# A change to a kernel

A Trainium2 kernel in raw Bass. Each change is traced through the code before it is run; then its result is given, and at the end why.

## The inputs

From the reference program:

~~~python
D_MODEL = 1024
BATCH = 1
SEQ = 512
DEPTH = 2
CHUNK = 64
N_MIXERS = 2
N_MLSTM = (DEPTH + 1) // 2
N_DIFF = DEPTH // 2
M_HEADS = 4
M_DK = D_MODEL // M_HEADS
M_DV = D_MODEL // M_HEADS
M_CONV = 4
M_IN_COLS = 2 * M_HEADS * M_DK + 2 * M_HEADS * M_DV + 2 * M_HEADS
D_HEADS = 8
D_HD = D_MODEL // (2 * D_HEADS)
D_VD = 2 * D_HD
D_IN_COLS = 3 * D_HEADS * D_VD
Q_BLOCK = 128
REL_BUCKETS = 32
REL_MAX_DIST = 128
D_FF = 2816
FFN_CONV = 3
LN_EPS = 1e-5
DEEPNORM_ALPHA = (2.0 * DEPTH) ** 0.25
DEEPNORM_BETA = (8.0 * DEPTH) ** -0.25
CTX_LEN = 256
GRID_W = 64
HEAD_DIM = 64
N_HEADS = D_MODEL // HEAD_DIM
CONV_CH = D_MODEL // 2
FOURIER_CH = D_MODEL // 2
FOURIER_GROUP = 64
CONV_WIDTH = 3
WIN_ROWS = 8
WIN_COLS = 16
D_FF_2 = 4 * D_MODEL
N_MOD = 6
EPS = 1e-6
_drawn_inputs = setup_inputs
def setup_inputs(seed=0):
    out = dict(first_inputs(seed))
    for name, value in second_inputs(seed + 1).items():
        if name != "x":
            out[name + "_2"] = value
    return out
def setup_inputs(seed=0):
    import zlib
    import numpy as np
    out = dict(_drawn_inputs(seed))
    spreads = {}
    factors = {'m_conv_b': 8.0,
     'm_norm_g': 8.0,
     'd_norm_g': 8.0,
     'f_conv_b': 5.436,
     'ctx_2': 24.464,
     'norm_mix_g_2': 5.683,
     'norm_mlp_g_2': 37.688,
     'na_q_g_2': 200.0,
     'na_k_g_2': 200.0,
     'na_rpb_2': 200.0,
     'c_ctx_2': 8.0,
     'na_w_qkv_2': 8.0,
     'na_w_out_2': 8.0}
    for name, (base, spread) in spreads.items():
        noise = np.random.default_rng([zlib.crc32(name.encode()), seed]).standard_normal(out[name].shape)
        drawn = base * np.exp(spread * noise) if base else spread * noise
        out[name] = __import__('jax').numpy.asarray(drawn.astype(out[name].dtype))
    for name, factor in factors.items():
        out[name] = (out[name] * factor).astype(out[name].dtype)
    return out
~~~

## The kernel

This version passes the check below. Parts that the changes do not touch are left out, as marked.

~~~python
from contextlib import ExitStack
import numpy as np
import concourse.bass as bass
from concourse import mybir
F32 = mybir.dt.float32
F32R = mybir.dt.float32r
ALU = mybir.AluOpType
ACT = mybir.ActivationFunctionType
AX = mybir.AxisListType.X
ds = bass.ds
P = 128
D = 1024
KT = D // P
T = 512
C = 256
TC = T + C
FF = 2816
FT = FF // P
MLP_GROUPS = 4
ALPHA = 4.0 ** 0.25
LAMBDA_INIT = 0.8 - 0.6 * float(np.exp(-0.3))
MH, DK = 4, 256
DH, DHD = 8, 64
NH, NHD = 16, 64
GRID = 64
ROWS = T // GRID
WIN = 16
MASKED = -1e30
NA_KEY0 = (0, 64, 192, 256)
NA_STRIP0 = (128, 64, 64, 0)
NA_MASK = (0, 1, 1, 2)
NA_VTILES = (0, 64, 128, 192, 256, 320, 384)
def plan():
    phases, j0, kinds, adas = [], 0, {}, [16]
    def add(kind, n, layer, src, fill, nk=KT, ctx=False, ada=None, **more):
        nonlocal j0
        phases.append(dict(kind=kind, n=n, layer=layer, src=src, fill=fill, nk=nk, ctx=ctx, ada=ada,
                           j0=j0, seen=kinds.get(kind, 0), **more))
        j0 += n
        kinds[kind] = kinds.get(kind, 0) + n
        if ada is not None:
            assert ada == adas[-1]
            adas.append(ada + n)
# ... lines 44 to 47 left out
    def ffn(layer, u_fill, h_fill, ada):
        for g in range(3):
            tiles = min(KT, FT - g * KT)
            up_ada, down_ada = ada[2 * g:2 * g + 2]
            add("up", 2 * tiles, layer, "u", u_fill, ada=up_ada, group=g)
            add("down", KT, layer, "h", h_fill, nk=tiles, ada=down_ada, group=g, last=g == 2, gate=5)
            h_fill += tiles
        return h_fill
# ... lines 56 to 59 left out
    h = ffn(1, 24, h, (140, 156, 164, None, 180, None))
    add("ab", 16, 2, "u", 32, ctx=True)
    add("res2", 8, 2, "o", 16, ctx=True, gate=2)
    def mlp(layer, u_fill, h_fill, ctx):
        for g in range(MLP_GROUPS):
            add("mlp_up", KT, layer, "u", u_fill, ctx=ctx, group=g)
            add("down", KT, layer, "h", h_fill, ctx=ctx, group=g, last=g == 3, gate=5)
            h_fill += KT
        return h_fill
    h = mlp(2, 40, h, True)
    add("na_q", 8, 3, "u", 48)
    add("na_k", 8, 3, "u", 48, ctx=True)
    add("na_v", 8, 3, "u", 48, ctx=True)
    add("res2", 8, 3, "o", 24, gate=2)
    mlp(3, 56, h, False)
    assert adas[-1] == NADA
    return phases, j0
NADA = 4 * 48
PHASES, NJ = plan()
def columns():
    at, n = {}, 0
    for name, width in (("bada", 2 * NADA), ("ln_g", 4 * KT), ("ln_b", 4 * KT),
                        ("mconv_w", 16 * 4), ("mconv_b", 16), ("mnorm_g", KT), ("dnorm_g", KT),
                        ("fconv_w", 2 * 3 * 2 * FT), ("fconv_b", 2 * 2 * FT), ("rms_g", 4 * KT),
                        ("abconv_w", 3 * 4), ("qg", 1), ("kg", 1), ("gate_b", 1), ("eps5", 1), ("eps6", 1)):
        at[name] = (n, n + width)
        n += width
    return at, n
COL, NPRM = columns()
def ada_width(a):
    return 2 if 96 <= a < 164 else 1
def flat(ap):
    return ap.rearrange("p a n -> p (a n)")
class Steps:
    def __init__(self, engine, semaphore):
        self.engine, self.semaphore, self.count, self.offset = engine, semaphore, 0, 0
    def link(self, instruction):
        instruction.then_inc(self.semaphore, 1)
        self.count += 1
        self.engine.wait_ge(self.semaphore, self.offset + self.count)
    def enter(self, i, per):
        self.start, self.per, self.offset = self.count, per, i * per
    def leave(self, rounds):
        assert self.count - self.start == self.per, (self.count - self.start, self.per)
        self.count, self.offset = self.start + rounds * self.per, 0
def at_least(engine, semaphore, value):
    if not (isinstance(value, int) and value <= 0):
        engine.wait_ge(semaphore, value)
def is_first(i):
    return isinstance(i, int) and i == 0
# ... lines 110 to 125 left out
def build(nc, a, out):
    with ExitStack() as stack:
        sem_made = {}
        def S(name):
            if name not in sem_made:
                sem_made[name] = stack.enter_context(nc.semaphore(name))
            return sem_made[name]
        KB = 1024
        base = (nc.sbuf_base + 511) // 512 * 512
        A_X = base
        A_CT = A_X + 16 * KB
        A_B = A_CT + 8 * KB
        A_Y = A_B + 48 * KB
        A_U = A_Y + 24 * KB
        A_W = A_U + 48 * KB
        A_RAW = A_W + 32 * KB
        A_ADA = A_RAW + 8 * KB
        A_T = A_ADA + 8 * KB
        A_C = A_T + 6 * KB
        def at(name, shape, offset, dtype=F32):
            return nc.alloc_sbuf_tensor_at(name, [P] + shape, dtype, offset=offset)
        XT = at("XT", [KT, T], A_X)
        CT = at("CT", [KT, C], A_CT)
        Hh = at("Hh", [KT, TC], A_B, F32R)
        Hl = at("Hl", [KT, TC], A_B + 24 * KB, F32R)
        TG = at("TG", [2, T], A_Y + 16 * KB)
# ... lines 152 to 154 left out
        ZS = at("ZS", [TC], A_U)
        WH = at("WH", [4, KT, P], A_W, F32R)
        WL = at("WL", [4, KT, P], A_W + 16 * KB, F32R)
        RAW = at("RAW", [2, KT, P], A_RAW)
        ADA = at("ADA", [2, D], A_ADA)
        ADA0 = at("ADA0", [8, D], A_B + 16 * KB)
        CB = at("CB", [2, D], A_CT)
        TT = at("TT", [2, TC], A_T)
        RS = at("RS", [TC], A_T)
        UF = at("UF", [KT, TC], A_Y)
        SQ = at("SQ", [KT, T], A_B)
        OH = at("OH", [KT, T], A_B, F32R)
        OL = at("OL", [KT, T], A_B + 16 * KB, F32R)
        o = A_C
        IDENT = at("IDENT", [P], o); o += 512
        MEAN = at("MEAN", [P], o); o += 512
        HALF = at("HALF", [P], o); o += 512
        TRI = at("TRI", [P], o); o += 512
        PRM = at("PRM", [NPRM], o); o += (4 * NPRM + 31) // 32 * 32
        MOD = at("MOD", [NADA, 2], o); o += 8 * NADA
        AD = at("AD", [4, 2], o); o += 32
        G2 = at("G2", [KT, 2], o); o += 64
        B2 = at("B2", [KT, 2], o); o += 64
        GATE = at("GATE", [KT, 2], o); o += 64
        COLS = at("COLS", [32], o); o += 128
        FLOOR = at("FLOOR", [16], o); o += 64
        SS = at("SS", [32], o); o += 128
        RSC = at("RSC", [32], o); o += 128
        SM = at("SM", [64], o); o += 256
        assert o <= nc.sbuf_usable_end, (o, nc.sbuf_usable_end)
        QK = at("QK", [16, T], A_B)
        VX = at("VX", [4, MH, DK + 2], A_B + 32 * KB)
        OS = at("OS", [KT, T], A_B + 49 * KB)
        GW = at("GW", [KT, P], A_B)
        GWh = at("GWh", [KT, P], A_B + 4 * KB, F32R)
        GWl = at("GWl", [KT, P], A_B + 8 * KB, F32R)
        GR = at("GR", [8, T], A_B + 32 * KB)
        GM = at("GM", [3, T], A_B + 65 * KB)
        SEL = nc.alloc_sbuf_tensor_at("SEL", [4, 4, P], F32, offset=A_U + 40 * KB)
        HN = at("HN", [4, D], A_U)
        WT = at("WT", [4, T], A_U + 16 * KB)
        PT = at("PT", [2, 4, T], A_U + 24 * KB)
        QD = at("QD", [16, T], A_B)
        VD = at("VD", [4, D], A_B + 32 * KB)
        STRIP = at("STRIP", [2, T], A_Y)
        DLAM = at("DLAM", [4 * DHD], A_Y + 4 * KB)
        DTMP = at("DTMP", [4 * DHD], A_Y + 5 * KB)
        ZD = at("ZD", [3, 2, T], A_U + 32 * KB)
        PD = at("PD", [2, T], A_U + 24 * KB)
        PTD = at("PTD", [2, T], A_U + 28 * KB)
        AXT = at("AXT", [TC], A_T)
        PRODW = T + C + 3
        APR = at("APR", [PRODW], A_Y + 12 * KB)
        ACV = at("ACV", [PRODW], A_Y + 16 * KB)
        FTT = at("FTT", [4, TC], A_Y)
        OH2 = at("OH2", [KT, TC], A_B, F32R)
        OL2 = at("OL2", [KT, TC], A_B + 24 * KB, F32R)
        FG = at("FG", [6, 4, 2 * P], A_U)
        DCS = at("DCS", [2 * P], A_ADA)
        DX = at("DX", [2, 4, T], A_U + 25 * KB)
        DC = at("DC", [2, 2, C], A_U + 41 * KB)
        QN = at("QN", [KT, T], A_CT)
        VN = at("VN", [9, D], A_B + 8 * KB)
        KN = at("KN", [KT, TC], A_B + 44 * KB)
        ON = at("ON", [4, D], A_U)
        ZN = at("ZN", [3, T], A_U + 40 * KB)
        PN = at("PN", [2, T], A_U + 20 * KB)
        PTN = at("PTN", [2, T], A_U + 24 * KB)
# ... lines 223 to 226 left out
        NST = at("NST", [2, 384], A_U + 28 * KB)
        NBM = at("NBM", [2, 3, 256], A_U + 31 * KB)
        NMK = at("NMK", [3, 256], A_U + 37 * KB)
        NSQ = at("NSQ", [TC], A_B + 68 * KB)
        NRS = at("NRS", [2, TC], A_ADA)
        BANK = [stack.enter_context(nc.psum_tensor(f"bank{b}", [P, T], F32)) for b in range(2)]
        JUNK = stack.enter_context(nc.psum_tensor("junk", [P, 2 * T], F32))
        BANK += [JUNK[:, 0:T], JUNK[:, T:2 * T]]
        BANK += [stack.enter_context(nc.psum_tensor(f"bank{b}", [P, T], F32)) for b in range(4, 8)]
        def banks_of(p):
            return (0, 1, 4, 7) if p["layer"] < 2 else (0, 1)
        def bank_of(p, u):
            b = banks_of(p)
            return BANK[b[u % len(b)]]
        def prm(name, i=0, n=1):
            c = COL[name][0]
            return PRM[:, ds(c + i, n)]
        block = stack.enter_context(nc.Block())
        phases, njobs = PHASES, NJ
        E_READY = {"u": "u_ready", "h": "h_ready", "o": "o_ready"}
        def gate_of(tile, w=0):
            return GATE[:, ds(tile, 1), w:w + 1].rearrange("p a b -> p (a b)")
        def peeled(p):
            return p["j0"] == 0 or (p["seen"] == 0 and p["kind"] in ("v", "up", "na_k", "na_v", "res"))
        def first(p, kind, layer):
            return p["kind"] == kind and p["layer"] == layer and not (p.get("group") or 0)
        NA_J_END = next((p["j0"] for p in PHASES if first(p, "res2", 3)))
# ... lines 254 to 270 left out
        def norm_after(p):
            if p["kind"] == "res" or (p["kind"] == "down" and p["last"] and p["layer"] < 2):
                return "ln", 2 * p["layer"] + (p["kind"] == "down"), False
            if p["kind"] == "res2":
                return "rms", 2 * (p["layer"] - 2) + 1, p["layer"] == 2
            if p["kind"] == "down" and p["last"] and p["layer"] == 2:
                return "rms", 2, True
            return None
        D_J_END = next(p["j0"] for p in PHASES if first(p, "res", 1))
        F_J_END = next(p["j0"] for p in PHASES if first(p, "res2", 2))
        @block.sync
        def _(sp):
            sp.dma_start(CB[:, 0], a["cb"][0]).then_inc(S("cb_land"), 16)
            def load_raw(j, s):
                at_least(sp, S("lo_done"), j - 1)
                sp.dma_start(RAW[:, s], a["wst"][ds(j, 1)].rearrange("a p k n -> (a p) k n"))\
                    .then_inc(S(f"raw_land{s}"), 16)
            def load_ada(j, s):
                at_least(sp, S("ada_done"), j - 1)
                sp.dma_start(ADA[:, s], a["ast"][ds(j, 1)].rearrange("a p n -> (a p) n")).then_inc(S(f"ada_land{s}"), 16)
            for j in range(16):
                at_least(sp, S("ada_done"), j - 7)
                sp.dma_start(ADA0[:, j % 8], a["ast"][j]).then_inc(S(f"ada_begin{j % 8}"), 16)
                if j == 1:
                    sp.dma_start(PRM[:], a["prm"]).then_inc(S("prm_land"), 16)
                if j == 3:
                    sp.dma_start(GW[:], a["gw"]).then_inc(S("gw_land"), 16)
                if j == 7:
                    sp.dma_start(XT[:], a["xt"]).then_inc(S("x_land"), 16)
                if j in (10, 12):
                    load_raw(j // 2 - 5, j // 2 - 5)
            for dst, name in ((IDENT, "ident"), (MEAN, "mean"), (HALF, "half"), (TRI, "tri")):
                sp.dma_start(dst[:], a[name]).then_inc(S("const_land"), 16)
            pending = None
            for n, p in enumerate(phases):
                def body(i, p=p, ada_before=None):
                    for u in range(4):
                        if not (p["j0"] == 0 and is_first(i) and u < 2):
                            load_raw(i * 4 + (p["j0"] + u), u % 2)
                        if ada_before is not None:
                            load_ada(ada_before + u, u % 2)
                        elif not is_first(i) and p["ada"] is not None:
                            load_ada(i * 4 + (p["ada"] - 4 + u), u % 2)
# ... lines 314 to 324 left out
        def norm_pool(pool, p):
            idx = 2 * p["layer"] + (p["kind"] == "down")
            for t in range(KT):
                if idx == 3:
                    pool.wait_ge(S("x_sq0"), t + 1)
                else:
                    pool.wait_ge(S("uf_done"), 8 * UFILL[idx] + t + 1)
                ins = pool.tensor_scalar(XT[:, t], XT[:, t], prm("ln_g", 8 * idx + t), prm("ln_b", 8 * idx + t),
                                         ALU.mult, ALU.add)
                ins.then_inc(S("x_done"), 1)
        UFILL = {0: 1, 1: 2, 2: 3, 3: None}
        @block.gpsimd
        def _(pool):
            def lo(j, s4, s2):
                pool.wait_ge(S("hi_done"), j + 1)
                pool.tensor_tensor(WL[:, s4], RAW[:, s2], WH[:, s4].bitcast(F32), ALU.subtract)\
                    .then_inc(S("lo_done"), 1)
# ... lines 342 to 364 left out
                def body(i, p=p):
                    for u in range(4):
                        lo(i * 4 + (p["j0"] + u), u, u % 2)
# ... lines 368 to 377 left out
        def ffn_gelu(act, j, half):
            act.wait_ge(S("bank_read"), j + 1)
            act.activation(TG[:, half], TG[:, half], ACT.Gelu).then_inc(S("gelu_done"), 1)
        def ffn_hi(act, tile, pair, half):
            act.wait_ge(S("ffn_prod"), pair + 1)
            act.activation(flat(Hh[:, ds(tile, 1), 0:T]), TA2[:, half], ACT.Copy).then_inc(S("h_hi"), 1)
        def ffn_prod(dve, pair, half):
            dve.wait_ge(S("gelu_done"), pair + 1)
            dve.tensor_tensor(TA2[:, half], TA2[:, half], TG[:, half], ALU.mult).then_inc(S("ffn_prod"), 1)
        def ffn_lo(dve, tile, pair, half):
            dve.wait_ge(S("h_hi"), pair + 1)
            dve.tensor_tensor(flat(Hl[:, ds(tile, 1), 0:T]), TA2[:, half], flat(Hh[:, ds(tile, 1), 0:T]).bitcast(F32),
                              ALU.subtract).then_inc(S("h_ready"), 1)
        def ffn_conv(p, i, u):
            c0, b0 = COL["fconv_w"][0] + 3 * 2 * FT * p["layer"], COL["fconv_b"][0] + 2 * FT * p["layer"]
            tile = 8 * p["group"] + u // 2 + FT * (u % 2)
            return lambda tap: PRM[:, ds(i * 6 + (c0 + 3 * tile + tap), 1)], PRM[:, ds(i * 2 + (b0 + tile), 1)]
        def mlstm_squares(act, h):
            for i in range(4):
                act.wait_ge(S("m_h"), 4 * h + i + 1)
                at_least(act, S("act_ss"), 4 * h + i - 1)
                act.activation(TT[:, i % 2, 0:DK], HN[:, i, h * DK:(h + 1) * DK], ACT.Square,
                               accum_out=SS[:, 4 * h + i:4 * h + i + 1]).then_inc(S("act_ss"), 1)
        def load_strip(act, h):
            act.dma_start(STRIP[:, h % 2], a["strip"][h]).then_inc(S(f"strip_land{h % 2}"), 16)
        def load_nstrip(act, h):
            act.dma_start(NST[:, h % 2], a["nstrip"][h]).then_inc(S(f"nstrip_land{h % 2}"), 16)
        def diff_exp(act, it):
            n_keys = P * (it % 4 + 1)
            act.wait_ge(S("d_max"), it + 1)
            for c in range(2):
                m, q = 8 + 4 * (it % 2) + c, 16 + 4 * (it % 2) + c
                act.activation(ZD[:, it % 3, c, 0:n_keys], ZD[:, it % 3, c, 0:n_keys], ACT.Exp, bias=SM[:, m:m + 1],
                               accum_out=SM[:, q:q + 1]).then_inc(S("d_exp"), 1)
        def diff_square(act, it):
            h, b = divmod(it, 4)
            act.wait_ge(S("d_av"), it + 1)
            at_least(act, S("d_sq"), it - 1)
            act.activation(ON[:, b, h * P:(h + 1) * P], BANK[6 + it % 2][:, 0:P], ACT.Copy)
            act.activation(TT[:, it % 2, 0:P], BANK[6 + it % 2][:, 0:P], ACT.Square,
                           accum_out=SS[:, 8 * b + h:8 * b + h + 1]).then_inc(S("d_sq"), 1)
        def head_norm_act(act, i, u, s0):
            src, w = (KN, TC) if s0 else (QN, T)
            step = i * 4 + (s0 + u)
            at_least(act, S("n_ms"), step)
            act.activation(NSQ[:, 0:w], flat(src[:, ds(i * 4 + u, 1), 0:w]), ACT.Square).then_inc(S("n_sq"), 1)
            act.wait_ge(S("n_ms"), step + 1)
            at_least(act, S("n_scaled"), step - 1)
            ins = act.activation(NRS[:, u % 2, 0:T], BANK[4][:], ACT.Sqrt, bias=prm("eps6"))
            if s0:
                ins = act.activation(NRS[:, u % 2, T:TC], BANK[7][:, 256:512], ACT.Sqrt, bias=prm("eps6"))
            ins.then_inc(S("n_root"), 1)
# ... lines 430 to 435 left out
            def split_hi(t):
                if t == 1:
                    act.wait_ge(S("n_scaled"), 2 * KT)
                if t >= 2:
                    act.wait_ge(S("n_score"), 8 * (t - 1))
                act.activation(QNh[t % 2][:], QN[:, t], ACT.Copy)
                act.activation(KNh[:, t % 2], KN[:, t], ACT.Copy).then_inc(S("n_hi"), 1)
# ... lines 443 to 445 left out
            def context_scores(it):
                act.wait_ge(S("n_score"), it + 1)
                if it >= 3:
                    act.wait_ge(S("n_exp"), it - 2)
                act.activation(ZN[:, it % 3, 256:512], BANK[2 + it % 2][:, 0:C], ACT.Copy).then_inc(S("n_zc"), 1)
            def numerators(it):
                act.wait_ge(S("n_max"), it + 1)
                if it >= 2:
                    act.wait_ge(S("n_turned"), it - 1)
                act.activation(PN[:, it % 2], ZN[:, it % 3], ACT.Exp, bias=SM[:, 8 + it % 2:9 + it % 2],
                               accum_out=SM[:, 16 + it % 2:17 + it % 2]).then_inc(S("n_exp"), 1)
# ... lines 457 to 480 left out
        def after_act(act, p, ln_act, rms_act, steps):
            what = norm_after(p)
            is_last = p is phases[-1]
            if what is None:
                return
            if what[0] == "ln":
                ln_act(p, what[1])
                if what[1] == 3 and not is_last:
                    rms_act(0, True)
            elif not is_last:
                rms_act(what[1], what[2])
        @block.scalar
        def _(act):
            steps = Steps(act, S("act_step"))
            def round_hi(j, u):
                at_least(act, S("pe_job"), j - 3)
                act.wait_ge(S(f"raw_land{u % 2}"), j // 2 * 16 + 16)
                act.activation(WH[:, u], RAW[:, u % 2], ACT.Copy).then_inc(S("hi_done"), 1)
            def round_next(i, p, u):
                c = p["j0"] + u + 3
                if isinstance(i, int):
                    j = 4 * i + c
                    if j < njobs:
                        round_hi(j, j % 4)
                    return
                act.wait_ge(S("pe_job"), i * 4 + (c - 3))
                act.wait_ge(S(f"raw_land{c % 2}"), i * 32 + (c // 2 * 16 + 16))
                act.activation(WH[:, c % 4], RAW[:, c % 2], ACT.Copy).then_inc(S("hi_done"), 1)
# ... lines 509 to 524 left out
            def ln_act(p, idx):
# ... lines 526 to 530 left out
                for t in range(KT):
                    act.wait_ge(S("centred"), 8 * k + t + 1)
                    act.activation(SQ[:, t], XT[:, t], ACT.Square).then_inc(S("squared"), 1)
                act.wait_ge(S("var_sum"), k + 1)
                act.activation(RS[:, 0:T], BANK[6][:], ACT.Sqrt, bias=prm("eps5")).then_inc(S("std_done"), 1)
# ... lines 536 to 640 left out
            for n, p in enumerate(phases):
# ... lines 642 to 720 left out
                def body(i, p=p):
                    for u in range(4):
                        round_next(i, p, u)
                        epilogue(i, p, u)
# ... lines 725 to 733 left out
                after_act(act, p, ln_act, rms_act, steps)
        def turn_out(pe, src, count, ready, done, banks, free):
            for t in range(KT):
                if t >= len(banks):
                    pe.wait_ge(S(free), t - len(banks) + 1)
                for b in range(4):
                    pe.wait_ge(S(ready), count(t, b))
                    mm = pe.transpose(BANK[banks[t % len(banks)]][:, b * P:(b + 1) * P], src[:, b, t * P:(t + 1) * P], IDENT[:])
                mm.then_inc(S(done), 1)
        def mlstm_pe(pe):
# ... lines 744 to 746 left out
            def av(h):
                for i in range(4):
                    n = 4 * h + i
                    pe.wait_ge(S("m_pt"), n + 1)
                    if n >= 2:
                        pe.wait_ge(S("m_h"), n - 1)
                    for s in range(i + 1):
                        mm = pe.matmul(BANK[4 + i % 2][:, 0:DK + 1], PT[:, h % 2, s, (i - s) * P:(i - s + 1) * P],
                                       VX[:, s, h, 0:DK + 1], start=s == 0, stop=s == i)
                    mm.then_inc(S("m_av"), 1)
            for h in range(MH):
# ... lines 758 to 761 left out
                else:
                    pe.wait_ge(S("sel_land"), 16)
                pe.matmul(BANK[6 + h % 2][:], SEL[0:4, h], GM[0:4, 0], start=True, stop=True).then_inc(S("m_mb"), 1)
                for s in range(4):
                    if h >= 1:
# ... lines 767 to 775 left out
        def diff_pe(pe):
            pe.wait_ge(S("bank_read"), D_J_END)
            pe.wait_ge(S("v_out"), 16)
            def scores(it):
                h, b = divmod(it, 4)
                for c in range(2):
                    if it >= 2:
                        pe.wait_ge(S("strip_used"), it - 1)
                    mm = pe.matmul(BANK[2 * (it % 2) + c][:, 0:P * (b + 1)], QD[64 * c:64 * c + 64, h, b * P:(b + 1) * P],
                                   QD[64 * c:64 * c + 64, 8 + h, 0:P * (b + 1)], start=True, stop=True)
                mm.then_inc(S("d_score"), 1)
            def turn(it):
                h, b = divmod(it, 4)
                pe.wait_ge(S("d_p"), it + 1)
                if it >= 2:
                    pe.wait_ge(S("d_pt"), it - 1)
                for s in range(b + 1):
                    mm = pe.transpose(BANK[4 + it % 2][:, s * P:(s + 1) * P], PD[:, it % 2, s * P:(s + 1) * P], IDENT[:])
                mm.then_inc(S("d_turned"), 1)
            def av(it):
                h, b = divmod(it, 4)
                pe.wait_ge(S("d_pt"), it + 1)
                if it >= 2:
                    pe.wait_ge(S("d_sq"), it - 1)
                for s in range(b + 1):
                    mm = pe.matmul(BANK[6 + it % 2][:, 0:P], PTD[:, it % 2, s * P:(s + 1) * P], VD[:, s, h * P:(h + 1) * P],
                                   start=s == 0, stop=s == b)
                mm.then_inc(S("d_av"), 1)
# ... lines 804 to 814 left out
        def fourier_pe(pe):
            pe.wait_ge(S("bank_read"), F_J_END)
            pe.wait_ge(S("dcs_land"), 16)
            for it in range(12):
# ... lines 819 to 821 left out
                for q in range(2):
                    mm = pe.matmul(BANK[4 + it % 4][:, q * 256:(q + 1) * 256], FTT[:, 2 * half + q, i_ * P:(i_ + 1) * P],
                                   DCS[:], start=True, stop=True)
                mm.then_inc(S("f_first"), 1)
            pe.wait_ge(S("f_g_act"), 6)
# ... lines 827 to 845 left out
                    pe.wait_ge(S("nz_done"), it - 1)
                t, q = h // 2, slice(b * P, (b + 1) * P)
                if it % 8 == 0:
                    pe.wait_ge(S("n_lo"), t + 1)
                for bank, keys in ((it % 2, slice(NA_KEY0[b], NA_KEY0[b] + 256)), (2 + it % 2, slice(T, TC))):
                    passes = ((QNh[t % 2][r, q], KNh[r, t % 2, keys]), (QNh[t % 2][r, q], KNl[r, t, keys]),
                              (QNl[r, t, q], KNh[r, t % 2, keys]))
                    for m, (w, x) in enumerate(passes):
                        mm = pe.matmul(BANK[bank][:, 0:256], w, x, start=m == 0, stop=m == 2)
                mm.then_inc(S("n_score"), 1)
            def turn(it):
                pe.wait_ge(S("n_exp"), it + 1)
                if it >= 2:
                    pe.wait_ge(S("n_pt"), it - 1)
                for s in range(4):
                    mm = pe.transpose(BANK[4 + it % 2][:, s * P:(s + 1) * P], PN[:, it % 2, s * P:(s + 1) * P], IDENT[:])
                mm.then_inc(S("n_turned"), 1)
            def av(it):
                h, b = divmod(it, 4)
                pe.wait_ge(S("n_pt"), it + 1)
                if it >= 2:
                    pe.wait_ge(S("n_o"), it - 1)
                t = h // 2
                v0 = NA_VTILES.index(NA_KEY0[b])
                v1 = NA_VTILES.index(NA_KEY0[b] + P)
                for s, tile in enumerate((v0, v1, 7, 8)):
                    mm = pe.matmul(BANK[6 + it % 2][:, 0:P], PTN[:, it % 2, s * P:(s + 1) * P], VN[:, tile, t * P:(t + 1) * P],
                                   start=s == 0, stop=s == 3)
                mm.then_inc(S("n_av"), 1)
            n = NH * 4
            scores(0)
            scores(1)
            pe.wait_ge(S("vn_out"), 3 * KT)
            for it in range(n):
                if it + 2 < n:
                    scores(it + 2)
                turn(it)
                if it >= 1:
                    av(it - 1)
            av(n - 1)
            turn_out(pe, ON, lambda t, b: 64, "n_o", "n_back", (4, 5, 6, 7), "o_lo_na")
        @block.tensor
        def _(pe):
            pe.wait_ge(S("gate_lo"), 1)
            for k in range(KT):
                pe.wait_ge(S("u_ready"), k + 1)
                for m, (w, x) in enumerate(((GWh, Uh), (GWh, Ul), (GWl, Uh))):
                    mm = pe.matmul(BANK[2][:], w[:, k], x[:, k, 0:T], start=k == 0 and m == 0, stop=k == KT - 1 and m == 2)
            mm.then_inc(S("gates_pe"), 1)
            def v_turn(i, p, u):
                kind = p["kind"]
                j = i * 4 + (p["j0"] + u)
                jj = i * 4 + (p["seen"] + u)
                pe.wait_ge(S("bank_read"), j + 1)
                if kind == "v":
                    at_least(pe, S("v_out"), jj - 1)
                    for b in range(4):
                        mm = pe.transpose(BANK[5 + u % 2][:, b * P:(b + 1) * P], TT[:, u % 2, b * P:(b + 1) * P], IDENT[:])
                else:
                    at_least(pe, S("vn_out"), 3 * jj)
                    pe.wait_ge(S("n_root"), i * 4 + (8 + u + 1))
                    starts = NA_VTILES + (T, T + P)
                    for b, s0 in enumerate(starts):
                        mm = pe.transpose(BANK[5 + b // 4][:, (b % 4) * P:(b % 4 + 1) * P], TT[:, u % 2, s0:s0 + P], IDENT[:])
                mm.then_inc(S("v_turned" + kind), 1)
            def head_norm_pe(i, p, u):
                isv = p["kind"] == "na_v"
                step = i * 4 + (8 * isv + u)
                pe.wait_ge(S("n_sq"), step + 1)
                at_least(pe, S("n_root"), step)
                mm = pe.matmul(BANK[4][:], HALF[:], NSQ[:, 0:T], start=True, stop=True)
                if isv:
                    at_least(pe, S("vn_out"), i * 12 + 3 * u)
                    mm = pe.matmul(BANK[7][:, 256:512], HALF[:], NSQ[:, T:TC], start=True, stop=True)
                mm.then_inc(S("n_ms"), 1)
            def stream(i, p):
                for u in range(4):
                    j = i * 4 + (p["j0"] + u)
                    pe.wait_ge(S("lo_done"), j + 1)
                    at_least(pe, S("bank_read"), j + 1 - len(banks_of(p)))
                    ready = S(E_READY[p["src"]])
                    xh, xl = {"u": (Uh, Ul), "h": (Hh, Hl), "o": (OH2, OL2) if p["layer"] == 2 else (OH, OL)}[p["src"]]
                    for k in range(p["nk"]):
                        if k == 5 and p["kind"] in ("na_k", "na_v") and not (u == 0 and is_first(i)):
                            head_norm_pe(i, p, u - 1)
                        pe.wait_ge(ready, p["fill"] + k + 1)
                        st, en = k == 0, k == p["nk"] - 1
                        for m, (w, x) in enumerate(((WH, xh), (WH, xl), (WL, xh))):
                            mm = pe.matmul(bank_of(p, u)[:], w[:, u, k], x[:, k, 0:T], start=st and m == 0, stop=en and m == 2)
                            if p["ctx"]:
                                mm = pe.matmul(BANK[2 + u % 2][:, 0:C], w[:, u, k], x[:, k, T:TC],
                                               start=st and m == 0, stop=en and m == 2)
                    mm.then_inc(S("pe_job"), 1)
                    if p["kind"] in ("v", "na_v") and not (u == 0 and is_first(i)):
                        v_turn(i, p, u - 1)
            def ln_pe(idx):
                pe.wait_ge(S("z_sum"), idx + 1)
                pe.matmul(BANK[5][:], MEAN[:], ZS[:, 0:T], start=True, stop=True).then_inc(S("mean_sum"), 1)
                if idx == 3:
                    for t in range(KT):
                        pe.wait_ge(S("ctx_sq"), t + 1)
                        pe.matmul(BANK[3][:, 0:C], MEAN[:], UF[:, t, T:TC], start=t == 0, stop=t == KT - 1)
                for t in range(KT):
                    pe.wait_ge(S("squared"), 8 * idx + t + 1)
                    mm = pe.matmul(BANK[6][:], MEAN[:], SQ[:, t], start=t == 0, stop=t == KT - 1)
                mm.then_inc(S("var_sum"), 1)
            def rms_pe(k, ctx):
                pe.wait_ge(S("zsq_sum"), k)
                mm = pe.matmul(BANK[5][:], MEAN[:], ZS[:, 0:T], start=True, stop=True)
                if ctx:
                    mm = pe.matmul(BANK[6][:, 0:C], MEAN[:], ZS[:, T:TC], start=True, stop=True)
                mm.then_inc(S("ms_sum"), 1)
            for n, p in enumerate(phases):
                if first(p, "v", 0):
                    pe.wait_ge(S("const_land"), 16 * 4)
                    pe.wait_ge(S("gate_rows"), 1)
                    for q in range(2):
                        for b in range(4):
                            mm = pe.transpose(BANK[2][:, 16 * q + 4 * b:16 * q + 4 * b + 4], GM[0:4, 1 + q, b * P:(b + 1) * P],
                                              IDENT[0:4, 0:4])
                    mm.then_inc(S("gate_cols_pe"), 1)
                if first(p, "res", 0):
                    mlstm_pe(pe)
                if first(p, "res", 1):
                    diff_pe(pe)
                if first(p, "res2", 2):
                    fourier_pe(pe)
                if first(p, "res2", 3):
                    neighbourhood_pe(pe)
                rounds(pe, p["n"] // 4, lambda i, p=p: stream(i, p), peel=peeled(p) or p["kind"] in ("v", "na_v", "na_k"))
                if p["kind"] in ("na_k", "na_v"):
                    head_norm_pe(p["n"] // 4 - 1, p, 3)
                if p["kind"] in ("v", "na_v"):
                    v_turn(p["n"] // 4 - 1, p, 3)
                what = norm_after(p)
                if what and what[0] == "ln":
                    ln_pe(what[1])
                    if what[1] == 3 and p is not phases[-1]:
                        for t in range(KT):
                            pe.wait_ge(S("x_sq0"), t + 1)
                            mm = pe.matmul(BANK[5][:], MEAN[:], UF[:, t, 0:T], start=t == 0, stop=t == KT - 1)
                        mm.then_inc(S("ms_sum"), 1)
                elif what and p is not phases[-1]:
                    rms_pe(what[1], what[2])
        @block.vector
        def _(dve):
            steps = Steps(dve, S("dve_step"))
            link = steps.link
            def mod(layer, vec, w=0, n=1):
                m0 = layer * 48 + vec * 8
                return MOD[:, m0:m0 + 8, w:w + n]
            def ada_sum(i, a0, u, tile):
                if u == 0:
                    at_least(dve, S("ada_evac"), i + a0 // 4)
                if ada_width(a0) == 2:
                    dve.wait_ge(S("ada_done"), i * 4 + (a0 + u))
                    dve.tensor_tensor_reduce(JUNK[:], tile, CB[:, 0], 1.0, 0.0, ALU.mult, ALU.add, AD[:, u, 0:1])
                    dve.tensor_tensor_reduce(tile, tile, CB[:, 1], 1.0, 0.0, ALU.mult, ALU.add, AD[:, u, 1:2])\
                        .then_inc(S("ada_done"), 1)
                else:
                    dve.tensor_tensor_reduce(tile, tile, CB[:, 0], 1.0, 0.0, ALU.mult, ALU.add, AD[:, u, 0:1])\
                        .then_inc(S("ada_done"), 1)
            def ada_job(i, a0, u):
                dve.wait_ge(S(f"ada_land{u % 2}"), i * 32 + (16 * ((a0 - 16 + u) // 2) + 16))
                ada_sum(i, a0, u, ADA[:, u % 2])
            def ada_out(i, a0):
                w = ada_width(a0)
                dve.wait_ge(S("ada_done"), i * 4 + (a0 + 4))
                dve.tensor_tensor(MOD[:, ds(i * 4 + a0, 4), 0:w], AD[:, :, 0:w],
                                  PRM[:, ds(i * 8 + (COL["bada"][0] + 2 * a0), 8)].rearrange("p (a b) -> p a b", b=2)[:, :, 0:w],
                                  ALU.add).then_inc(S("ada_evac"), 1)
            def ln_gains(layer, vec, idx):
                dve.wait_ge(S("ada_evac"), 12 * (layer + 1))
                g, b = (PRM[:, COL[n][0] + 8 * idx:COL[n][0] + 8 * idx + 8].rearrange("p (t a) -> p t a", a=1) for n in ("ln_g", "ln_b"))
                link(dve.tensor_scalar(G2[:, :, 1:2], mod(layer, vec + 1), 1.0, None, ALU.add))
                link(dve.tensor_tensor(B2[:, :, 0:1], G2[:, :, 1:2], b, ALU.mult))
                link(dve.tensor_tensor(B2[:, :, 0:1], B2[:, :, 0:1], mod(layer, vec), ALU.add))
                link(dve.tensor_tensor(G2[:, :, 0:1], G2[:, :, 1:2], g, ALU.mult))
            def rms_gains(layer, vec, idx):
                dve.wait_ge(S("ada_evac"), 12 * (layer + 1))
                c0 = COL["rms_g"][0] + 8 * idx
                n = 1 if (layer, vec) == (3, 3) else 2
                link(dve.tensor_scalar(G2[:, :, 0:n], mod(layer, vec + 1, 0, n), 1.0, None, ALU.add))
                for w in range(n):
                    link(dve.tensor_tensor(G2[:, :, w:w + 1], G2[:, :, w:w + 1],
                                           PRM[:, c0:c0 + 8].rearrange("p (t a) -> p t a", a=1), ALU.mult))
                link(dve.tensor_copy(B2[:, :, 0:n], mod(layer, vec, 0, n)))
            def u_lo(fill, ctx=False):
                w = TC if ctx else T
                for t in range(KT):
                    dve.wait_ge(S("uf_done"), 8 * fill + t + 1)
                    dve.tensor_tensor(Ul[:, t, 0:w], UF[:, t, 0:w], Uh[:, t, 0:w].bitcast(F32), ALU.subtract)\
                        .then_inc(S("u_ready"), 1)
            dve.wait_ge(S("prm_land"), 16)
            dve.wait_ge(S("cb_ready"), 1)
            for g in range(4):
                for u in range(4):
                    j = 4 * g + u
                    dve.wait_ge(S(f"ada_begin{j % 8}"), 16 * (j // 8 + 1))
                    ada_sum(g, 0, u, ADA0[:, j % 8])
                ada_out(g, 0)
            dve.wait_ge(S("ada_evac"), 4)
            link(dve.tensor_scalar(G2[:, :, 0:1], mod(0, 1), 1.0, None, ALU.add))
            dve.tensor_copy(B2[:, :, 0:1], mod(0, 0)).then_inc(S("g2_done"), 1)
            u_lo(0)
            dve.wait_ge(S("gates_pe"), 1)
            gb = COL["gate_b"][0]
            link(dve.tensor_scalar(GR[0:4, 0], BANK[2][0:4, :], PRM[0:4, gb:gb + 1], None, ALU.add))
            link(dve.tensor_scalar(GR[0:4, 5], BANK[2][32:36, :], PRM[32:36, gb:gb + 1], None, ALU.add))
            dve.scalar_tensor_tensor(out=GR[0:4, 1], in0=GR[0:4, 5], scalar=-1.0, in1=GR[0:4, 5], op0=ALU.mult, op1=ALU.min)\
                .then_inc(S("gate_abs"), 1)
            link(dve.tensor_scalar(GR[0:4, 4], GR[0:4, 5], 0.0, None, ALU.min))
            dve.wait_ge(S("gate_ln"), 1)
            link(dve.tensor_tensor(GR[0:4, 6], GR[0:4, 4], GR[0:4, 3], ALU.subtract))
            link(dve.tensor_tensor_scan(GR[0:4, 7], GR[0:4, 6], GR[0:4, 6], 0.0, ALU.add, ALU.bypass))
            link(dve.tensor_tensor(GM[0:4, 1], GR[0:4, 0], GR[0:4, 7], ALU.subtract))
            link(dve.tensor_tensor_scan(GM[0:4, 0], GM[0:4, 1], GM[0:4, 1], 0.0, ALU.max, ALU.bypass))
            dve.tensor_tensor(GM[0:4, 2], GR[0:4, 7], GM[0:4, 0], ALU.add).then_inc(S("gate_rows"), 1)
            dve.wait_ge(S("gate_rows"), 1)
            link(dve.memset(VX[:, :, :, DK:DK + 2], 1.0))
            def conv(dst, bank, taps, weight, bias, begun=False):
                if not begun:
                    link(dve.tensor_scalar(dst, bank[:], weight(taps - 1), bias, ALU.mult, ALU.add))
                for back in range(1, taps):
                    ins = dve.scalar_tensor_tensor(out=dst[:, back:T], in0=bank[:, 0:T - back], scalar=weight(taps - 1 - back),
                                                   in1=dst[:, back:T], op0=ALU.mult, op1=ALU.add)
                    if back < taps - 1:
                        link(ins)
                ins.then_inc(S("bank_read"), 1)
            def sum_x(jl):
                link(dve.tensor_tensor(ZS[:, 0:T], ZS[:, 0:T], flat(XT[:, ds(jl, 1)]), ALU.add))
            def residual_begin(i, p, u):
                jl = i * 4 + u
                dve.wait_ge(S("bank_read"), i * 4 + (p["j0"] + u + 1))
                dve.scalar_tensor_tensor(out=flat(XT[:, ds(jl, 1)]), in0=flat(XT[:, ds(jl, 1)]), scalar=ALPHA, in1=TT[:, u % 2, 0:T],
                                         op0=ALU.mult, op1=ALU.add).then_inc(S("y_used"), 1)
                if p["kind"] == "res":
                    dve.wait_ge(S("y_used"), i * 4 + (p["ybase"] + u + 1))
                    sum_x(jl)
            def residual(i, p, u, bank, cbank):
                jl, j = i * 4 + u, i * 4 + (p["j0"] + u)
                dve.wait_ge(S("pe_job"), j + 1)
                ins = dve.scalar_tensor_tensor(out=flat(XT[:, ds(jl, 1)]), in0=bank[:], scalar=gate_of(jl),
                                               in1=flat(XT[:, ds(jl, 1)]), op0=ALU.mult, op1=ALU.add)
                if p["ctx"]:
                    ins = dve.scalar_tensor_tensor(out=flat(CT[:, ds(jl, 1)]), in0=cbank[:, 0:C], scalar=gate_of(jl, 1),
                                                   in1=flat(CT[:, ds(jl, 1)]), op0=ALU.mult, op1=ALU.add)
                ins.then_inc(S("bank_read"), 1)
                dve.wait_ge(S("bank_read"), j + 1)
            def square_sum(i, p, u):
                w = TC if p["ctx"] else T
                sq = i * 4 + (p["sqbase"] + u)
                dve.sem_inc(S("x_tile"), 1)
                dve.wait_ge(S("x_sq"), sq + 1)
                link(dve.tensor_tensor(ZS[:, 0:w], ZS[:, 0:w], TT[:, 1, 0:w], ALU.add))
            def epilogue(i, p, u):
                kind = p["kind"]
# ... lines 1103 to 1107 left out
                if kind == "qk":
                    dve.wait_ge(S("pe_job"), j + 1)
                    at_least(dve, S("silu_done"), jj - 1)
                    conv(TT[:, u % 2, 0:T], bank, 4, lambda k: PRM[:, ds(i * 16 + (COL["mconv_w"][0] + 4 * u + k), 1)],
                         prm("mconv_b", jl))
                elif kind == "v":
                    dve.wait_ge(S("v_turnedv"), jj + 1)
                    src = BANK[5 + u % 2][:].rearrange("p (b n) -> p b n", b=4)
                    if p["layer"] == 0:
                        head, half = i * 2 + u // 2, u % 2
                        dst = VX[:, :, ds(head, 1), half * P:(half + 1) * P].rearrange("p b a n -> p b (a n)")
                    else:
                        dst = VD[:, :, ds(jl * P, P)]
                    dve.tensor_copy(dst, src).then_inc(S("v_out"), 1)
                elif kind == "na_k":
                    head_norm_dve(i, u, 0)
# ... lines 1124 to 1130 left out
                elif kind == "up":
                    half, pair = u // 2, i * 2 + (p["seen"] // 2 + u // 2)
                    dve.wait_ge(S("tap_done"), jj + 1)
                    conv((TG if u % 2 else TA2)[:, half], bank, 3, *ffn_conv(p, i, u), begun=True)
                    if not (is_first(i) and half == 0):
                        if u % 2 == 0:
# ... lines 1137 to 1160 left out
                elif kind == "ab":
                    if u == 1:
# ... lines 1163 to 1167 left out
                        dve.sem_inc(S("ab_prod"), 1)
                        wc = lambda k: PRM[:, ds(i * 3 + (COL["abconv_w"][0] + k), 1)]
                        n = PRODW - 2
                        link(dve.tensor_scalar(ACV[:, 1:1 + n], APR[:, 0:n], wc(0), None, ALU.mult))
# ... lines 1172 to 1186 left out
            def head_norm_dve(i, u, s0):
                src, w = (KN, TC) if s0 else (QN, T)
                dve.wait_ge(S("n_root"), i * 4 + (s0 + u + 1))
                link(dve.reciprocal(NRS[:, u % 2, 0:w], NRS[:, u % 2, 0:w]))
                tile = flat(src[:, ds(i * 4 + u, 1), 0:w])
                dve.scalar_tensor_tensor(out=tile, in0=tile, scalar=prm("kg") if s0 else SM[:, 40:41], in1=NRS[:, u % 2, 0:w],
                                         op0=ALU.mult, op1=ALU.mult).then_inc(S("n_scaled"), 1)
            def links(p):
                kind = p["kind"]
                ends = kind in ("res", "res2") or (kind == "down" and p["last"] and p["layer"] < 3)
                return {"qk": 3 * 4, "up": 4, "ab": 4 + 3, "na_k": 4, "na_v": 4}.get(kind, 4 if ends else 0)
            def before_res(p):
                dve.wait_ge(S("ada_evac"), 12 * (p["layer"] + 1))
                if p["layer"] < 2 and (p["kind"] == "down" or p["layer"] == 1):
                    dve.wait_ge(S("x_done"), 8 * (2 * p["layer"] + (p["kind"] == "down")))
                w = 2 if p["layer"] == 2 else 1
                link(dve.tensor_scalar(GATE[:, :, 0:w], mod(p["layer"], p["gate"], 0, w), 1.0 if p["layer"] < 2 else 0.0, None, ALU.add))
                dve.sem_inc(S("gate_ready"), 1)
# ... lines 1205 to 1223 left out
            def lo_one(fill, t, ctx=False):
                w = TC if ctx else T
                dve.wait_ge(S("uf_done"), 8 * fill + t + 1)
                dve.tensor_tensor(Ul[:, t, 0:w], UF[:, t, 0:w], Uh[:, t, 0:w].bitcast(F32), ALU.subtract).then_inc(S("u_ready"), 1)
# ... lines 1228 to 1246 left out
                def out_of(h):
                    for i in range(4):
                        n = 4 * h + i
                        dve.wait_ge(S("m_av"), n + 1)
                        bank = BANK[4 + i % 2]
                        link(dve.scalar_tensor_tensor(out=SM[:, 0:1], in0=bank[:, DK:DK + 1], scalar=-1.0,
                                                      in1=FLOOR[:, 4 * i + h:4 * i + h + 1], op0=ALU.mult, op1=ALU.max))
                        link(dve.tensor_tensor(SM[:, 0:1], SM[:, 0:1], bank[:, DK:DK + 1], ALU.max))
                        link(dve.reciprocal(SM[:, 1:2], SM[:, 0:1]))
                        dve.tensor_scalar(HN[:, i, h * DK:(h + 1) * DK], bank[:, 0:DK], SM[:, 1:2], None, ALU.mult).then_inc(S("m_h"), 1)
# ... lines 1257 to 1286 left out
            def diff_dve():
# ... lines 1288 to 1295 left out
                def logits(it):
# ... lines 1297 to 1306 left out
                    m = 8 + 4 * (it % 2)
                    dve.tensor_reduce(SM[:, m:m + 2], ZD[:, it % 3, :, 0:n], AX, ALU.max, negate=True).then_inc(S("d_max"), 1)
                def diff(it):
                    h, b = divmod(it, 4)
                    n = P * (b + 1)
                    dve.wait_ge(S("d_exp"), 2 * it + 2)
                    if it >= 2:
                        dve.wait_ge(S("d_turned"), it - 1)
                    q = 16 + 4 * (it % 2)
                    r = 24 + 4 * (it % 2)
                    link(dve.reciprocal(SM[:, r:r + 2], SM[:, q:q + 2]))
                    link(dve.tensor_scalar(PD[:, it % 2, 0:n], ZD[:, it % 3, 1, 0:n], SM[:, r + 1:r + 2], SM[:, 4:5], ALU.mult, ALU.mult))
                    dve.scalar_tensor_tensor(out=PD[:, it % 2, 0:n], in0=ZD[:, it % 3, 0, 0:n], scalar=SM[:, r:r + 1], in1=PD[:, it % 2, 0:n],
                                             op0=ALU.mult, op1=ALU.add).then_inc(S("d_p"), 1)
# ... lines 1321 to 1328 left out
                link(dve.reciprocal(RSC[:], RSC[:]))
                link(dve.tensor_scalar(SM[:, 32:40], PRM[:, COL["dnorm_g"][0]:COL["dnorm_g"][1]], 1.0 - LAMBDA_INIT, None, ALU.mult))
                for h in range(DH):
                    for b in range(4):
# ... lines 1333 to 1357 left out
            def neighbourhood_dve():
                def logits(it):
                    h, b = divmod(it, 4)
                    dve.wait_ge(S("n_score"), it + 1)
                    if b == 0:
                        dve.wait_ge(S("nbias_done"), h + 1)
                    if it >= 3:
                        dve.wait_ge(S("n_exp"), it - 2)
                    dve.tensor_tensor(ZN[:, it % 3, 0:256], BANK[it % 2][:, 0:256], NBM[:, h % 2, NA_MASK[b]], ALU.add)\
                        .then_inc(S("nz_done"), 1)
                    dve.wait_ge(S("nz_done"), it + 1)
                    dve.wait_ge(S("n_zc"), it + 1)
                    dve.tensor_reduce(SM[:, 8 + it % 2:9 + it % 2], ZN[:, it % 3], AX, ALU.max, negate=True).then_inc(S("n_max"), 1)
                def out_of(it):
                    h, b = divmod(it, 4)
                    dve.wait_ge(S("n_exp"), it + 1)
                    link(dve.reciprocal(SM[:, 24 + it % 4:25 + it % 4], SM[:, 16 + it % 2:17 + it % 2]))
                def store(it):
                    h, b = divmod(it, 4)
                    dve.wait_ge(S("n_av"), it + 1)
                    dve.tensor_scalar(ON[:, b, h * NHD:(h + 1) * NHD], BANK[6 + it % 2][:, h % 2 * NHD:(h % 2 + 1) * NHD], SM[:, 24 + it % 4:25 + it % 4],
                                      None, ALU.mult).then_inc(S("n_o"), 1)
# ... lines 1380 to 1397 left out
            for n, p in enumerate(phases):
# ... lines 1399 to 1419 left out
                if p["kind"] in ("res", "res2") or (p["kind"] == "down" and p["last"]):
                    link(dve.memset(ZS[:], 0.0))
                def body(i, p=p):
                    for u in range(4):
                        if p["ada"] is not None:
                            ada_job(i, p["ada"], u)
                        epilogue(i, p, u)
                    if p["ada"] is not None:
                        ada_out(i, p["ada"])
# ... lines 1429 to 1437 left out
                if what and what[0] == "ln":
                    ln(p, what[1], None)
                    if what[1] == 3:
                        if not is_last:
                            rms(0, 2, 0, 0, True)
                elif what and not is_last:
                    k = what[1]
                    if k == 1:
                        rms(1, 2, 3, 2, True)
                    elif k == 2:
                        rms(2, 3, 0, 1, True)
                    else:
                        rms(3, 3, 3, 3, False)
def feature_columns(v):
    return v.reshape(-1, P).T
def jobs(w, row_tiles, col_tiles):
    k, n = w.shape
    blocks = w.reshape(k // P, P, n // P, P)
    out = np.zeros((len(col_tiles), P, KT, P), w.dtype)
    for i, c in enumerate(col_tiles):
        out[i, :, :len(row_tiles)] = blocks[row_tiles, :, c].transpose(1, 0, 2)
    return out
def bucket(rel):
    n = -rel
    large = 8 + (np.log(np.maximum(np.abs(n), 1).astype(np.float32) / np.float32(8)) / np.float32(np.log(16.0))
                 * np.float32(8)).astype(np.int32)
    return np.where(n < 0, 16, 0) + np.where(np.abs(n) < 8, np.abs(n), np.minimum(large, 15))
# ... lines 1465 to 1472 left out
    def ffn(l):
        for g in range(3):
            tiles = list(range(8 * g, min(8 * g + 8, FT)))
            st.append(jobs(i["f_w_up"][l], every, [c for t in tiles for c in (t, FT + t)]))
            st.append(jobs(i["f_w_down"][l], tiles, range(KT)))
    def mlp(l):
        for g in range(MLP_GROUPS):
            st.append(jobs(i["mlp_w1_2"][l], every, range(8 * g, 8 * g + 8)))
            st.append(jobs(i["mlp_w2_2"][l], list(range(8 * g, 8 * g + 8)), range(KT)))
# ... lines 1482 to 1498 left out
    def put(name, v):
        prm[:, COL[name][0]:COL[name][1]] = v.reshape(P, -1)
# ... lines 1501 to 1550 left out
def kernel(**inputs):
    import concourse.bacc as _bacc
    from concourse.bass_utils import run_bass_kernel_spmd as _run
    arrays = layout({k: np.asarray(v) for k, v in inputs.items()})
    nc = _bacc.Bacc("TRN2", target_bir_lowering=False, num_devices=1)
    tensors = {name: nc.dram_tensor(f"in_{name}", v.shape, mybir.dt.from_np(v.dtype), kind="ExternalInput").ap()
               for name, v in arrays.items()}
    out = nc.dram_tensor("out_xt", (P, KT, T), F32, kind="ExternalOutput").ap()
    build(nc, tensors, out)
    r = _run(nc, [{f"in_{name}": v for name, v in arrays.items()}], core_ids=[0])
    xt = r.results[0]["out_xt"]
    return np.ascontiguousarray(xt.transpose(1, 0, 2).reshape(D, T).T)[None]
~~~

## The check

Each version is built for the chip and then run in the instruction-level simulator with its race detector on. The run must end, and the outputs must be finite and agree with the reference within bounds. A version can fail by a data race, a semaphore race, a deadlock, NaN or inf, wrong values, a read of memory that it has not written, or a refusal by the build. The simulator fills memory that was never written with NaN and refuses most reads of bytes that still belong to an earlier tile. The race detector takes semaphore waits and drains, with what follows from them, as order. Queue order serves between TensorE's matmuls and transposes, except in the row-tile case below; on another engine it does not order a compute instruction's write after an earlier compute instruction's read, whatever the distance. It also counts as data races, when nothing orders them, two engines on one PSUM bank and 32-partition quadrant, reads included; two matmuls from different row tiles of one tiling mode into one bank and quadrant; and two Pool instructions in which different Q7 cores both read or both write the same 16 partitions, the cores being counted from each operand's start partition. A wait on an engine's compute instruction covers its earlier compute instructions. Most reads of SBUF or PSUM bytes last written under another tensor's name are refused, padding included.

## Change 1, to the kernel above

~~~diff
--- before.py
+++ after.py
@@ -938,6 +938,9 @@
                     mm.then_inc(S("pe_job"), 1)
                     if p["kind"] in ("v", "na_v") and not (u == 0 and is_first(i)):
                         v_turn(i, p, u - 1)
+            def stay_warm(n, src):
+                for _ in range(n):
+                    pe.matmul(BANK[4][:], MEAN[:], src, start=True, stop=True)
             def ln_pe(idx):
                 pe.wait_ge(S("z_sum"), idx + 1)
                 pe.matmul(BANK[5][:], MEAN[:], ZS[:, 0:T], start=True, stop=True).then_inc(S("mean_sum"), 1)
@@ -949,12 +952,14 @@
                     pe.wait_ge(S("squared"), 8 * idx + t + 1)
                     mm = pe.matmul(BANK[6][:], MEAN[:], SQ[:, t], start=t == 0, stop=t == KT - 1)
                 mm.then_inc(S("var_sum"), 1)
+                stay_warm(5 if idx == 3 else 8, PRM[:, 0:T])
             def rms_pe(k, ctx):
                 pe.wait_ge(S("zsq_sum"), k)
                 mm = pe.matmul(BANK[5][:], MEAN[:], ZS[:, 0:T], start=True, stop=True)
                 if ctx:
                     mm = pe.matmul(BANK[6][:, 0:C], MEAN[:], ZS[:, T:TC], start=True, stop=True)
                 mm.then_inc(S("ms_sum"), 1)
+                stay_warm(8, PRM[:, 0:T])
             for n, p in enumerate(phases):
                 if first(p, "v", 0):
                     pe.wait_ge(S("const_land"), 16 * 4)
@@ -985,6 +990,7 @@
                             pe.wait_ge(S("x_sq0"), t + 1)
                             mm = pe.matmul(BANK[5][:], MEAN[:], UF[:, t, 0:T], start=t == 0, stop=t == KT - 1)
                         mm.then_inc(S("ms_sum"), 1)
+                        stay_warm(8, PRM[:, 0:T])
                 elif what and p is not phases[-1]:
                     rms_pe(what[1], what[2])
         @block.vector
~~~

### Trace

1. The hunks.
   - Hunk 1 defines `stay_warm(n, src)`: n matmuls into all of `BANK[4]`, stationary `MEAN`, moving `src`, each with `start=True, stop=True` and no increment.
   - Hunk 2, in `ln_pe`: after the `var_sum` increment, 8 of them (5 for idx 3), moving `PRM[:, 0:T]`.
   - Hunk 3, in `rms_pe`: 8 after `ms_sum`.
   - Hunk 4: 8 after the `ms_sum` that follows `ln_pe(3)`.

2. Is the operand legal? `NPRM` is 384+32+32+64+16+8+8+264+88+32+12+5 = 945, so columns 0..511 lie inside the tile. `MEAN` is 128x128 F32, `PRM` F32, the output 512 fp32 columns, one 2 KiB bank. The Trainium skill's PSUM page gives exactly that as the limit. `MEAN[:]` with F32 moving data is already the form used with `ZS`. It is legal.

3. Who wrote `PRM` and `MEAN` before the first trip? `sp.dma_start(PRM[:], a["prm"])` raises `prm_land`; DVE waits for 16 before its first `u_ready`, and PE waits for `u_ready` at the gates. `MEAN` is covered by PE's `pe.wait_ge(S("const_land"), 16 * 4)` at the layer-0 v phase. Both sit in the `A_C` area under their own names, and no printed line writes either later. How `layout` fills `prm` is left out, but the DMA writes the whole tile and the warm results have no consumer.

4. Does a warm matmul overwrite job data in `BANK[4]` still being read? For layers 0 and 1 the ring is `(0, 1, 4, 7)`, so u=2 uses bank 4. In an eight-job res phase the last bank-4 job is j0+6. `ln_pe` begins with `z_sum >= idx+1`. In the res path `residual_begin` waits `bank_read` to j+1 before updating XT, and `sum_x` follows. In the down path `residual` reads the bank itself and increments `bank_read`. The increment of `z_sum` is in a left-out line, but the following matmul consumes the completed `ZS`, hence the sum over all eight tiles. The warm matmuls come later still, behind `squared` to 8*idx+8, whose chain starts from centred XT. The job reads are closed.

5. Does anything read or write `BANK[4]` during the norm? Printed norm lines use `BANK[5]` for the mean, `BANK[6]` for variance and, at idx 3, `BANK[3]`; `act.activation(RS..., BANK[6][:], ACT.Sqrt...)` reads bank 6. DVE's ada sums write `JUNK`, banks 2 and 3. Bank 4 is a separate PSUM tensor. The remaining parts of `rms_act` and `rms` are left out; PE gives them sums only in banks 5, 6 and 3.

6. What of the rms sites? k=1 follows res2 of layer 2, whose streams use banks 0 to 3. Bank 4's last use is Fourier work, partly left out; the stream waits for `o_ready` on the outputs derived from it, and `zsq_sum` follows all eight residuals. k=2 comes after the layer-2 MLP, with nothing new in bank 4. k=3 follows `turn_out(..., (4, 5, 6, 7), "o_lo_na")`: tiles 0 and 4 use bank 4, and the projection consumes the split outputs before `zsq_sum` can reach 3. The left-out splits are not inspected, but the data dependency requires those reads first.

7. Can a warm write corrupt the next user? After `ln_pe(0)` comes up: u=2 starts bank 4 with `start=True`, and its reader waits for `pe_job` of that newer job. The skill's PSUM page states that matmuls start and complete in program order, so the warm writes are finished by then. Layer-1 qk and v behave alike; after k=2 the next bank-4 writer is `head_norm_pe`, with readers behind `n_ms`. Each starts a fresh group, and no accumulation group stays open in bank 4 across a site. Clearing bits there leaves banks 5 and 6 alone.

8. Do row tiles break queue order? The warm matmul uses all 128 rows. The 64-row score matmuls go to banks 0 to 3, and `SEL[0:4]` goes to 6 and 7. Bank 4's printed neighbours are full-row matmuls or transposes.

9. Semaphores and progress: no increment or wait is added, and every count `var_sum`, `ms_sum`, `pe_job` is unchanged. At idx 3 the five warm matmuls precede the `UF` matmuls into bank 5, only delaying them.

10. The riskiest access is the write at `ln_pe`, because bank 4 belongs to the job ring there; the `bank_read` wait feeding the sums, then `z_sum`, closes it. Nothing open remains in the printed lines, so a pass is forecast, with small doubt over left-out bank-4 readers.

Verdict before the run: it passes the check (chance of passing: 92 in 100).

### Result

The version passed the check. It also gave the right result on a Trainium2 chip.

## Why change 1 passed

A near version read memory that it had not written, or went out of bounds:

~~~text
RuntimeError: Attempt to read data for sbuf tensor ZS_57 (id: 14) accessed memory that's potentially conflicting with
  - Uh_55 (line 146, 
~~~

From that version to this one:

~~~diff
--- before.py
+++ after.py
@@ -953,5 +953,5 @@
                     mm = pe.matmul(BANK[6][:], MEAN[:], SQ[:, t], start=t == 0, stop=t == KT - 1)
                 mm.then_inc(S("var_sum"), 1)
-                stay_warm(5 if idx == 3 else 8, SQ[:, KT - 1])
+                stay_warm(5 if idx == 3 else 8, PRM[:, 0:T])
             def rms_pe(k, ctx):
                 pe.wait_ge(S("zsq_sum"), k)
@@ -960,5 +960,5 @@
                     mm = pe.matmul(BANK[6][:, 0:C], MEAN[:], ZS[:, T:TC], start=True, stop=True)
                 mm.then_inc(S("ms_sum"), 1)
-                stay_warm(8, ZS[:, 0:T])
+                stay_warm(8, PRM[:, 0:T])
             for n, p in enumerate(phases):
                 if first(p, "v", 0):
@@ -991,5 +991,5 @@
                             mm = pe.matmul(BANK[5][:], MEAN[:], UF[:, t, 0:T], start=t == 0, stop=t == KT - 1)
                         mm.then_inc(S("ms_sum"), 1)
-                        stay_warm(8, SQ[:, KT - 1])
+                        stay_warm(8, PRM[:, 0:T])
                 elif what and p is not phases[-1]:
                     rms_pe(what[1], what[2])
~~~

The easiest place to break is the operand that the warm matmuls stream. They are issued after `mm.then_inc(S("ms_sum"), 1)`, or in `ln_pe` after the `var_sum` increment, and raise no semaphore, so a wait for that count does not cover them. Whatever they read must therefore not be rewritten by another engine behind that wait. `stay_warm(8, PRM[:, 0:T])` meets this: `PRM` has 945 columns in the `A_C` area, `sp.dma_start(PRM[:], a["prm"])` fills it once, and no printed line writes it again.

The near version read `ZS[:, 0:T]` in `rms_pe` after the `ms_sum` increment. `ZS` lies at `A_U`, and the message says its bytes conflict with `Uh`. So the norm had started to write `Uh` over `ZS` while the warm reads were pending. The waits before the `Uh` write are in left-out lines; likely, of PE's counts, ACT waits for `ms_sum` only. The earlier matmul on `ZS` in `rms_pe` was safe because the increment follows it.

The other risk, `BANK[4]`, is closed for the job ring: in a res phase `residual_begin` waits for `bank_read`, in a down phase `residual` reads the bank itself, and `ln_pe` starts only at `z_sum`.

The rule comes from the check's statement that a wait on an engine's compute instruction covers its earlier compute instructions, and from the message on `ZS` and `Uh`.

The trace in hindsight. The forecast was right. Step 3 decided it for the streamed operand: `PRM` and `MEAN` are loaded before the first trip and "no printed line writes either later". Steps 4 to 7 close the bank that is written. Recounted: `NPRM` is 945, the last bank-4 job of an eight-job phase is j0+6, and `turn_out` puts tiles 0 and 4 there. Steps 4, 5 and 6 rested in part on left-out lines (the `z_sum` increment, `rms_act`, `rms`, the Fourier and neighbourhood splits), and said so. The pass settles the doubt over left-out bank-4 readers for the simulator, and the chip run gave the right result.

To carry over. When filler matmuls are added after the instruction that signals a semaphore, check that the bytes they read are not reused by an engine released by that semaphore, and that the PSUM bank they write has no reader or open accumulation group at that point.
